# A change to a kernel

A Trainium2 kernel in raw Bass. Each change is traced through the code before it is run; then its result is given, and at the end why.

## The inputs

From the reference program:

~~~python
D_MODEL = 1024
BATCH = 1
SEQ = 256
DEPTH = 2
CHUNK = 64
Q_BLOCK = 128
ROPE_THETA = 500000.0
HEAD_DIM = 64
MLA_HEADS = 8
DIFF_HEADS = 4
FOX_HEADS = 4
D_MIX = (MLA_HEADS + DIFF_HEADS + FOX_HEADS) * HEAD_DIM
MLA_Q_RANK = 384
MLA_KV_RANK = 256
MLA_NOPE = 64
MLA_ROPE = 32
MLA_V = HEAD_DIM
DIFF_QK = HEAD_DIM // 2
DIFF_V = HEAD_DIM
DIFF_ROT = DIFF_QK // 4
DIFF_W = DIFF_HEADS * HEAD_DIM
FOX_W = FOX_HEADS * HEAD_DIM
IN_SPLITS = (MLA_Q_RANK, MLA_KV_RANK, MLA_ROPE,
             DIFF_W, DIFF_W, DIFF_W,
             FOX_W, FOX_W, FOX_W, FOX_HEADS)
IN_COLS = MLA_Q_RANK + MLA_KV_RANK + MLA_ROPE + 3 * DIFF_W + 3 * FOX_W + FOX_HEADS
N_EXPERTS = 16
N_GROUPS = 4
GROUP_SIZE = N_EXPERTS // N_GROUPS
TOP_K = 2
D_EXPERT = 512
DEEPNORM_ALPHA = (2 * DEPTH) ** 0.25
DEEPNORM_BETA = (8 * DEPTH) ** -0.25
LN_EPS = 1e-5
RMS_EPS = 1e-6
NEG_INF = -1e30
F32 = jnp.float32
D_FF = 2816
FFN_RESIDUAL = 0.5
SSD_HEADS = 16
SSD_HEAD_DIM = 64
SSD_GROUPS = 2
WINDOW = 128
def setup_inputs(seed=0):
    out = dict(first_inputs(seed))
    for name, value in second_inputs(seed + 1).items():
        if name != "x":
            out[name + "_2"] = value
    return out
def setup_inputs(seed=0):
    import zlib
    import numpy as np
    out = dict(_drawn_inputs(seed))
    spreads = {}
    factors = {'mla_q_norm_g': 8.0,
     'mla_kv_norm_g': 3.213,
     'diff_lam_k1': 3.323,
     'diff_subln_g': 2.715,
     'mem_norm_2': 7.332,
     'mem_knorm_2': 8.0,
     'ssd_conv_b_2': 3.858,
     'attn_bqkv_2': 4.569,
     'attn_qnorm_2': 7.84,
     'attn_knorm_2': 8.0,
     'attn_sinks_2': 18.825,
     'attn_bo_2': 4.142,
     'xattn_norm_2': 8.0,
     'xattn_qnorm_2': 8.0}
    for name, (base, spread) in spreads.items():
        noise = np.random.default_rng([zlib.crc32(name.encode()), seed]).standard_normal(out[name].shape)
        drawn = base * np.exp(spread * noise) if base else spread * noise
        out[name] = jnp.asarray(drawn.astype(out[name].dtype))
    for name, factor in factors.items():
        out[name] = (out[name] * factor).astype(out[name].dtype)
    return out
~~~

## The kernel

This version passes the check below. Parts that the changes do not touch are left out, as marked.

~~~python
from collections import Counter, namedtuple
from contextlib import ExitStack
import math
import numpy as np
import concourse.bass as bass
from concourse import mybir
F32 = mybir.dt.float32
F32R = mybir.dt.float32r
I32 = mybir.dt.int32
ACT = mybir.ActivationFunctionType
ALU = mybir.AluOpType
AXX = mybir.AxisListType.X
D, T, DEPTH, HD = 1024, 256, 2, 64
F, NE, FE = 2816, 16, 512
CW = 2048
NS, NR = 3, 3
SCR = 19240
ALPHA = (2 * DEPTH) ** 0.25
NEG = -1e30
# ... lines 20 to 23 left out
def constants():
# ... lines 25 to 29 left out
    q1 = 128 + p
# ... lines 31 to 38 left out
    out["c16"] = np.tile(np.arange(16, 0, -1), (128, 1))
    out["half"] = np.full((128, 8), -0.5)
    return out
# ... lines 42 to 47 stand in the diff
    t = np.arange(256)
    bands = np.zeros((128, 2, 4, 256))
    for w in range(4):
        n = 2 << w
        for s in range(2):
            si = s * 128 + p
            d = t[None, :] - si[:, None]
# ... lines 55 to 67 stand in the diff
        out[name] = (at, a.shape[1])
        at += a.shape[1]
    return out, at
# ... lines 71 to 87 left out
    at = 0
# ... lines 89 to 94 left out
    return sum(c for _, c in ROWS[stage])
# ... lines 96 to 99 left out
        per = CW // w
        kt = K // 128
        for k0 in range(0, kt, per):
            out.append((n0, w, k0, min(per, kt - k0)))
    return out
def pack_moving(W):
    K, N = W.shape
    return [W[k0 * 128:(k0 + n) * 128, n0:n0 + w].reshape(n, 128, w).transpose(1, 0, 2).reshape(-1)
            for n0, w, k0, n in plan_moving(K, N)]
# ... lines 109 to 111 left out
    return np.stack([g, u], axis=1).reshape(-1)
# ... lines 113 to 136 left out
STREAM += [("mem_wkv", sizes_moving(D, 2 * D)), ("ffn10", [CW] * len(plan_gated(F // 128))),
           ("ssd_xbc", [CW] * 6), ("ssd_z", sizes_moving(D, D + 16)), ("pool_in", sizes_moving(D, D)),
           ("pool_w", [CW]), ("out_pool", sizes_moving(D, D)), ("out_ssd", sizes_moving(D, D)),
# ... lines 140 to 145 stand in the diff
        out[f"w_in{l}"] = pack_moving(i["w_in"][l])
        out[f"uq{l}"] = pack_moving(i["mla_w_uq"][l])
        out[f"ukv{l}"] = pack_moving(i["mla_w_ukv"][l])
# ... lines 149 to 160 left out
    even, odd = x[:, 0::2].reshape(D, 768), x[:, 1::2].reshape(D, 768)
    out["ssd_xbc"] = [pack_pair(even, odd, f) for f in range(6)]
    pw = i["pool_w_2"][0].reshape(4, 2, 128, 2, 128)
# ... lines 164 to 170 stand in the diff
    f = np.float32
    out = {"const": np.concatenate(list(constants().values()), axis=1).astype(f)}
    for n, a in late_constants().items():
# ... lines 174 to 181 left out
    for l in range(DEPTH):
# ... lines 183 to 186 left out
        out[f"row_ln2{l}"] = np.concatenate([i["ln2_g"][l], i["ln2_b"][l]])
        out[f"row_xat{l}"] = i["xattn_qnorm_2"][l]
# ... lines 189 to 195 stand in the diff
    out["mem"] = i["mem_2"][0]
    out["pos"] = np.ascontiguousarray(i["positions"].reshape(2, 128).T)
    out["router"] = np.ascontiguousarray(i["router_w"].reshape(8, 128, 16).transpose(1, 0, 2).reshape(128, 128))
    return out
Mark = namedtuple("Mark", "sem value")
# ... lines 201 to 206 left out
class Clerk:
# ... lines 208 to 214 left out
    def tick(self, *keys, sem=None, by=1):
        sem = sem or self.name
        self.n[sem] += by
        for key in keys:
            self.K.at[key] = Mark(sem, self.n[sem])
        return self.K.sem[sem], by
# ... lines 221 to 223 left out
    def need(self, *keys):
        out = []
        for key in keys:
            if key is None or self.dry:
                continue
            if isinstance(key, list):
                out += self.need(*key)
                continue
            sem, value = key if isinstance(key, Mark) else self.K.at[key]
            if value > self.seen.get(sem, 0):
                self.seen[sem] = value
                out.append((self.K.sem[sem], value))
        return out
    def end(self, stage):
        self.K.at["end", stage, self.name] = self.last
# ... lines 239 to 243 left out
def ends(stage):
    return [("end", stage, e) for e in ENGINES]
# ... lines 246 to 249 left out
        after = Counter(c.n)
# ... lines 251 to 289 left out
    for _ in woven(steps, width):
        pass
def bc(ap, axis, n):
    ap = ap.unsqueeze(axis)
    shape = list(ap.shape)
    shape[axis] = n
    return ap.broadcast_to(shape)
def r3(ap, b):
    return ap.rearrange("p (a b) -> p a b", b=b)
PAIRS = [(0, 1), (2, 3)]
class Kernel:
    def __init__(self, nc, ctx, d):
        self.nc, self.d = nc, d
        def sb(name, n, dt=F32):
            return ctx.enter_context(nc.sbuf_tensor(name, [128, n], dt))
        self.stage = [sb(f"stage{i}", CW) for i in range(NS)]
        self.hi = [sb(f"hi{i}", CW, F32R) for i in range(NR)]
        self.lo = [sb(f"lo{i}", CW, F32R) for i in range(NR)]
        self.thi = sb("thi", 8 * T, F32R)
        self.tlo = sb("tlo", 8 * T, F32R)
        self.ahi = sb("ahi", 4 * T, F32R)
        self.alo = sb("alo", 4 * T, F32R)
        self.X = sb("X", 2 * D)
        self.gb_ = sb("gb_", 2 * D)
# ... lines 314 to 316 left out
        self.maskr = sb("maskr", 640, F32R)
        self.identr = self.maskr[:, 0:128]
# ... lines 319 to 324 stand in the diff
                 "d_const", "d_x", "d_rw", "d_row", "d_ln", "d_late", "d_out")
        self.sem = {n: ctx.enter_context(nc.semaphore("s_" + n)) for n in names}
        self.at = {}
        self.ident = self.c("ident")
# ... lines 329 to 351 left out
    def row(self, stage, name):
        a, b = row_at(stage, name)
        return self.rows[:, a:b]
    def x(self, tt):
        return self.X[:, tt * D:(tt + 1) * D]
    def room(self, at, n, count=None):
# ... lines 358 to 363 stand in the diff
        if i >= NS:
            for w in c.need(("hi", i - NS, 1), ("lo", i - NS, 1)):
                s.wait_ge(*w)
        s.dma_start(self.stage[i % NS][:, :n], src).then_inc(*c.tick(("ld", i), sem=f"ld{i % NS}", by=16))
    def split_act(self, a, c):
# ... lines 369 to 373 left out
        for p, (x, y) in enumerate(((0, n // 2), (n // 2, n))):
            for w in c.need(("ld", i), ("used", i - NR) if i >= NR else None):
                a.wait_ge(*w)
            a.activation(self.hi[i % NR][:, x:y], self.stage[i % NS][:, x:y], ACT.Copy).then_inc(
                *c.tick(("hi", i, p), sem="hi"))
# ... lines 379 to 389 left out
                *c.tick(("lo", i, p), sem="lo"))
    def pieces(self, c, name, Kd, N):
        kt = Kd // 128
        turn = 0
        for n0, w, k0, n in plan_moving(Kd, N):
# ... lines 395 to 397 left out
    def moving_pe(self, t, c, S, name, Kd, N, ready, free, src=None, turned=False):
        thi, tlo = src or (self.thi, self.tlo)
        kt = Kd // 128
        turn = 0
        for n0, w, k0, n in plan_moving(Kd, N):
# ... lines 403 to 422 left out
            if early:
# ... lines 424 to 427 left out
                m.then_inc(*c.tick(("used", i), *([(S, name, "mm", turn, tt) for tt in range(2)] if full else []),
                                   sem="used"))
# ... lines 430 to 432 left out
            else:
                part(range(n), range(2)).then_inc(*c.tick(("used", i), sem="used"))
            yield
            turn += full
    def pair_pe(self, t, c, S, name, f, bank, ready, free, turned=False):
        i = c.chunk(name)
        hi, lo = self.hi[i % NR], self.lo[i % NR]
        for x in c.need(("hi", i, 1), ("lo", i, 1), free, None if turned else ready):
            t.wait_ge(*x)
        def part(s, ks):
# ... lines 443 to 450 left out
        if turned:
            for k in range(0, 8, 2):
                for x in c.need(ready[k // 2]):
                    t.wait_ge(*x)
                part(0, (k, k + 1))
# ... lines 456 to 465 stand in the diff
                for tt in range(2):
# ... lines 467 to 477 stand in the diff
                a.activation(hi[:, k0 * T:(k0 + kk) * T], bank[:, :kk * T], ACT.Copy).then_inc(
                    *c.tick((S, tag, "hi", n)))
            else:
# ... lines 481 to 492 stand in the diff
                sl = slice(k0 * T, (k0 + kk) * T)
                v.tensor_tensor(lo[:, sl], bank[:, :kk * T], hi[:, sl].bitcast(F32), ALU.subtract).then_inc(
                    *c.tick((S, tag, "lo", n)))
            else:
                for j in range(kk):
                    sl = slice((k0 + j) * T, (k0 + j + 1) * T)
                    v.scalar_tensor_tensor(lo[:, sl], bank[:, j * T:(j + 1) * T], self.vec(scale, k0 + j),
                                           hi[:, sl].bitcast(F32), ALU.mult, ALU.subtract).then_inc(
                        *c.tick((S, tag, "lo", n)))
    @staticmethod
    def turned(S, tag, kts=8):
        return [(S, tag, "lo", n) for n in range((kts + 1) // 2)]
    def ln_dve(self, v, c, S, src, ready, ln):
        st = [self.st[:, tt * 32:(tt + 1) * 32] for tt in range(2)]
        for tt in range(2):
            for h in range(2):
                for w in c.need(ready):
                    v.wait_ge(*w)
                v.bn_stats(st[tt][:, h * 6:(h + 1) * 6], src[tt][:, h * 512:(h + 1) * 512]).then_inc(*c.tick())
            for w in c.need(c.last):
                v.wait_ge(*w)
            v.bn_aggr(st[tt][:, 12:14], st[tt][:, 0:12]).then_inc(*c.tick())
# ... lines 515 to 517 left out
        for tt in range(2):
# ... lines 519 to 528 left out
        st = [self.st[:, tt * 32:(tt + 1) * 32] for tt in range(2)]
        for tt in range(2):
# ... lines 531 to 554 left out
        for tt in range(2):
            self.rms_act(a, c, S, ("n", tt), src[tt], 1, D, ready[tt], 64 + 8 * tt, junk)
    def rms_x_dve(self, v, c, S, src, out):
        for tt in range(2):
# ... lines 559 to 564 left out
        for tt in range(2):
# ... lines 566 to 573 left out
    def heads_pe(self, t, c, S, tag, src, n, width, ready, banks, free):
        for m, part in enumerate(self.blocks(n)):
            bank = self.bank[banks[m % len(banks)]]
            for w in c.need(ready, (S, tag, "ev", m - len(banks)) if m >= len(banks) else free[m]):
                t.wait_ge(*w)
            for j, (i, tt) in enumerate(part):
                ins = t.transpose(bank[0:width, j * 128:(j + 1) * 128], src(tt, i), self.ident)
            ins.then_inc(*c.tick((S, tag, "tp", m)))
    def heads_act(self, a, c, S, tag, n, width, dst, banks, p0=0, free=None):
        for m, part in enumerate(self.blocks(n)):
            if m % 2 == 0:
                for w in c.need((S, tag, "tp", m), free):
                    a.wait_ge(*w)
                i0 = part[0][0] * T
                a.activation(dst[p0:p0 + width, i0:i0 + len(part) * 128],
                             self.bank[banks[m % len(banks)]][0:width, :len(part) * 128], ACT.Copy).then_inc(
                    *c.tick((S, tag, "ev", m)))
    def heads_dve(self, v, c, S, tag, n, width, dst, banks, p0=0, free=None):
        for m, part in enumerate(self.blocks(n)):
            if m % 2:
                for w in c.need((S, tag, "tp", m), free):
                    v.wait_ge(*w)
                i0 = part[0][0] * T
                v.tensor_copy(dst[p0:p0 + width, i0:i0 + len(part) * 128],
                              self.bank[banks[m % len(banks)]][0:width, :len(part) * 128]).then_inc(
                    *c.tick((S, tag, "ev", m)))
    def heads(self, S, tag, n):
        return [(S, tag, "ev", m) for m in range(len(self.blocks(n)))]
    @staticmethod
    def parts(n):
        def one(u):
            for p in range(4):
                order.append((u, p))
                yield
            order.append((u, 4))
        order = []
        interleave([one(u) for u in range(n)], 2)
        return order
    def attention_pe(self, t, c, S, units, ready, free, sc, pt):
        for u, p in self.parts(len(units)):
            unit = units[u]
            H, nk = len(unit["heads"]), unit["nk"]
            per, nt, dv = 512 // nk, nk // 128, unit["dv"]
# ... lines 617 to 623 stand in the diff
                        t.matmul(bank[:, :hb * nk], self.identr, bc(unit["mask"], 1, hb), start=True, stop=False)
                    m = unit["scores"](t, bank[:, (j % per) * nk:(j % per + 1) * nk], unit["heads"][j],
                                       j % per == per - 1 or j == H - 1)
                m.then_inc(*c.tick((S, "scores", u)))
# ... lines 628 to 650 left out
    def attention_dve(self, v, c, S, units, pt, st2=None):
        for u, p in self.parts(len(units)):
            unit = units[u]
            H, nk = len(unit["heads"]), unit["nk"]
            per, nt, dv, scale = 512 // nk, nk // 128, unit["dv"], unit["scale"]
            c0 = 96 + 80 * (u % 2)
            m, s, x, b = (self.st[:, c0 + 16 * i:c0 + 16 * i + H] for i in range(4))
            if p == 1:
# ... lines 659 to 666 left out
                if "shift" in unit:
                    v.scalar_tensor_tensor(m, m, scale, unit["shift"], ALU.mult, ALU.add).then_inc(*c.tick())
                    for w in c.need(c.last):
                        v.wait_ge(*w)
                    v.tensor_tensor(b, unit["shift"], m, ALU.subtract).then_inc(*c.tick((S, "bias", u)))
                elif "sink" in unit:
                    v.scalar_tensor_tensor(m, m, scale, unit["sink"], ALU.mult, ALU.max).then_inc(*c.tick())
                    for w in c.need(c.last):
                        v.wait_ge(*w)
                    v.tensor_tensor(x, unit["sink"], m, ALU.subtract).then_inc(*c.tick())
                    v.tensor_scalar(b, m, -1.0, None, ALU.mult).then_inc(*c.tick((S, "bias", u)))
                else:
                    v.tensor_scalar(b, m, -scale, None, ALU.mult).then_inc(*c.tick((S, "bias", u)))
            elif p == 3:
                if "sink" in unit:
                    for w in c.need((S, "expx", u)):
# ... lines 683 to 687 left out
                if "lam" in unit:
                    for w in c.need(c.last):
                        v.wait_ge(*w)
                    v.tensor_scalar(s[:, 1:H:2], s[:, 1:H:2], unit["lam"], None, ALU.mult).then_inc(*c.tick())
# ... lines 692 to 696 left out
            elif p == 4:
                hp = 512 // dv
                for i in range((H + hp - 1) // hp):
                    hb = min(hp, H - i * hp)
                    ps = r3(self.bank[6 + (u + i) % 2][:, :hb * dv], dv)
                    rr = bc(s[:, i * hp:i * hp + hb], 2, dv)
                    for w in c.need((S, "pv", u, i), c.last):
                        v.wait_ge(*w)
                    if "lam" in unit:
                        o8 = r3(st2[:, (u % 2) * 512:(u % 2) * 512 + hb * dv], dv)
                        v.tensor_tensor(o8, ps, rr, ALU.mult).then_inc(*c.tick())
                        for w in c.need(c.last):
                            v.wait_ge(*w)
                        v.tensor_tensor(r3(unit["out"], dv), o8[:, 0:hb:2, :], o8[:, 1:hb:2, :], ALU.subtract).then_inc(
                            *c.tick((S, "o", u)))
                    else:
                        v.tensor_tensor(r3(unit["out"], dv)[:, i * hp:i * hp + hb, :], ps, rr, ALU.mult).then_inc(
                            *c.tick((S, "o", u)))
                if "then" in unit:
                    unit["then"](v, c, "dve", (S, "o", u))
    def attention_act(self, a, c, S, units, sc, pt):
        for u, p in self.parts(len(units)):
            unit = units[u]
            H, nk, scale = len(unit["heads"]), unit["nk"], unit["scale"]
            per, nt = 512 // nk, nk // 128
            c0 = 96 + 80 * (u % 2)
            s, x, b = (self.st[:, c0 + 16 * i:c0 + 16 * i + H] for i in (1, 2, 3))
            if p == 2:
                for j in range(H):
                    for w in c.need((S, "bias", u), [(S, "pT", u - 2, n) for n in range(units[u - 2]["nb"])] if u > 1 else None):
                        a.wait_ge(*w)
                    ps = self.bank[PAIRS[u % 2][j // per]][:, (j % per) * nk:(j % per + 1) * nk]
# ... lines 729 to 742 left out
    def gated_pe(self, t, c, S, name, plan, ready, turned, free4, free0, aside=None):
# ... lines 744 to 770 left out
    def gated_act(self, a, c, S, name, plan, at, gate=False, aside=None):
# ... lines 772 to 795 left out
    def gated_dve(self, v, c, S, name, plan, at, gate=False, aside=None):
# ... lines 797 to 813 left out
    def add_dve(self, v, c, S, name, pair_turn, bias=None):
        turn, n0, w, full = pair_turn
# ... lines 816 to 818 left out
        for tt in range(2):
# ... lines 820 to 829 left out
        for _ in self.pieces(c, name, D, D):
# ... lines 831 to 834 left out
    def rms_turn_act(self, a, c, S, before, gain, at):
        xn, junk = self.room(at, D, 2), self.room(at + 2 * D, D)
        self.rms_x_act(a, c, S, [self.x(0), self.x(1)], self.xs(before), junk)
        self.turn_act(a, c, S, "n", 8, scale=gain)
    def rms_turn_dve(self, v, c, S, before, gain, at):
        xn = self.room(at, D, 2)
        self.rms_x_dve(v, c, S, [self.x(0), self.x(1)], xn)
        self.turn_dve(v, c, S, "n", 8, scale=gain)
    def rms_turn_pe(self, t, c, S, at, free):
        xn = self.room(at, D, 2)
        self.turn_pe(t, c, S, "n", lambda tt: xn[tt], 8, self.normed(S), free)
    def begin_act(self, a, c):
        for _ in range(NR - 1):
# ... lines 848 to 853 left out
        for _ in range(NR - 1):
# ... lines 855 to 865 left out
        at = q_at + 4096
        att = self.room(at, 4096)
        qT, kT = self.room(at + 4096, 8 * T), self.room(at + 6144, 8 * T)
# ... lines 869 to 876 left out
        proj, q, kf, vv, att, qT, kT, fqT, fkT, o, y = self.mixer_rooms()
        col = lambda tt, i: self.col(proj, tt, i)
# ... lines 879 to 884 left out
            def scores(t, out, h, last):
                fox = kw.get("fox")
                m = t.matmul(out, qT_[p0:p1, h * T + tt * 128:h * T + tt * 128 + 128], kT_[p0:p1, h * T:h * T + nk],
                             start=False, stop=last and not fox)
                if fox:
                    m = t.matmul(out, lb[0][:, h * 128:(h + 1) * 128], self.zto[:, 128:128 + nk], start=False,
                                 stop=last and tt == 0)
                    if tt:
                        m = t.matmul(out, lb[1][:, h * 128:(h + 1) * 128], self.zto[:, 0:256], start=False, stop=last)
                return m
# ... lines 895 to 897 left out
        def vals(src, h0, two=1):
            return lambda j, k: src(k)[:, (h0 + j // two) * 64:(h0 + j // two + 1) * 64]
        units = []
        for tt, hs in ((0, range(8)), (1, range(4)), (1, range(4, 8))):
# ... lines 902 to 904 left out
        for tt in (0, 1):
            units.append(unit(tt, list(range(4)), 768, 384, fkT, fqT, 0, 64, scale=0.125, shift=cum[tt], fox=True,
                              v=vals(lambda k: col(k, 8), 0)))
        for tt, hs in ((0, range(8)), (1, range(4)), (1, range(4, 8))):
# ... lines 909 to 912 left out
        for tt in range(2):
# ... lines 914 to 929 left out
        S, before = f"mix{l}", "in" if l == 0 else f"moe{l - 1}"
        proj, q, kf, vv, att, qT, kT, fqT, fkT, o, y = self.mixer_rooms()
        col = lambda tt, i: self.col(proj, tt, i)
# ... lines 933 to 936 left out
        for i, _ in enumerate(self.moving_pe(t, c, S, w_in, D, IN_COLS, self.turned(S, "x"), [(None, None)] * 2,
                                             turned=True)):
# ... lines 939 to 947 left out
        for _ in self.moving_pe(t, c, S, uq, 384, 768, self.turned(S, "q", 3), [evs[4], evs[3]], (self.ahi, self.alo), turned=True):
# ... lines 949 to 953 left out
        for _ in self.moving_pe(t, c, S, ukv, 256, 1024, self.turned(S, "kv", 2),
                                [[(S, uq, "ev", turn, tt) for tt in range(2)] for turn in range(2)], turned=True):
# ... lines 956 to 976 left out
        for _ in self.moving_pe(t, c, S, w_out, D, D, self.turned(S, "o"), [(None, None)] * 2, turned=True):
# ... lines 978 to 980 left out
        S, before = f"mix{l}", "in" if l == 0 else f"moe{l - 1}"
        proj, q, kf, vv, att, qT, kT, fqT, fkT, o, y = self.mixer_rooms()
# ... lines 983 to 996 left out
        for i, (turn, n0, w, full) in enumerate(self.pieces(c, w_in, D, IN_COLS)):
# ... lines 998 to 1014 left out
        for turn, n0, w, full in self.pieces(c, uq, 384, 768):
# ... lines 1016 to 1023 left out
        both = self.st[:, 0:8]
# ... lines 1025 to 1029 left out
        a.activation(both, both, ACT.Exp, scale=-1.0).then_inc(*c.tick())
        for w in c.need(c.last):
            a.wait_ge(*w)
        a.activation(both, both, ACT.Ln, bias=1.0).then_inc(*c.tick((S, "lln")))
        for turn, n0, w, full in self.pieces(c, ukv, 256, 1024):
# ... lines 1035 to 1049 left out
        for _ in self.pieces(c, w_out, D, D):
# ... lines 1051 to 1073 left out
        for tt in range(2):
# ... lines 1075 to 1105 left out
        S, before = f"mix{l}", "in" if l == 0 else f"moe{l - 1}"
        proj, q, kf, vv, att, qT, kT, fqT, fkT, o, y = self.mixer_rooms()
        col = lambda tt, i: self.col(proj, tt, i)
        R = lambda n: self.row("mla", n)
# ... lines 1110 to 1133 left out
        for i, (turn, n0, w, full) in enumerate(self.pieces(c, w_in, D, IN_COLS)):
# ... lines 1135 to 1166 left out
        for _ in self.pieces(c, uq, 384, 768):
# ... lines 1168 to 1170 left out
        for tt in range(2):
# ... lines 1172 to 1175 left out
        both, tmp = self.st[:, 0:8], self.st[:, 16:24]
        lb = [proj[tt][:, 0:512] for tt in range(2)]
        for tt in range(2):
# ... lines 1179 to 1189 left out
        for tt in range(2):
            v.tensor_scalar(r3(lb[tt], 128), bc(lf[tt], 2, 128), -8.0, None, ALU.mult).then_inc(*c.tick((S, "lb")))
        for turn, n0, w, full in self.pieces(c, ukv, 256, 1024):
# ... lines 1193 to 1211 left out
        for turn, n0, w, full in self.pieces(c, w_out, D, D):
# ... lines 1213 to 1223 left out
        S, before = f"mix{l}", "in" if l == 0 else f"moe{l - 1}"
        proj, q, kf, vv, att, qT, kT, fqT, fkT, o, y = self.mixer_rooms()
        for w in c.need(ends(before)):
            g.wait_ge(*w)
        for tt in range(2):
# ... lines 1229 to 1238 left out
        R = {"es": self.room(0, 2048), "xT": self.room(2048, 8 * T), "mm": self.room(4096, D, 2)}
# ... lines 1240 to 1255 left out
        S, R = f"moe{l}", self.moe_rooms(l)
# ... lines 1257 to 1266 left out
        for tt in range(2):
# ... lines 1268 to 1287 left out
        S, R = f"moe{l}", self.moe_rooms(l)
# ... lines 1289 to 1334 left out
        S, R = f"moe{l}", self.moe_rooms(l)
# ... lines 1336 to 1347 left out
        b4, h1, h2 = r3(bi, 2), r3(g1, 2), r3(g2, 2)
# ... lines 1349 to 1427 left out
        for turn, n0, w, full in self.pieces(c, "mem_wkv", D, 2 * D):
# ... lines 1429 to 1441 left out
        S, R = f"moe{l}", self.moe_rooms(l)
# ... lines 1443 to 1454 left out
        S, R = f"moe{l}", self.moe_rooms(l)
# ... lines 1456 to 1458 left out
        for tt in range(2):
# ... lines 1460 to 1472 left out
        S, R = f"moe{l}", self.moe_rooms(l)
# ... lines 1474 to 1481 left out
        S, R = f"moe{l}", self.moe_rooms(l)
# ... lines 1483 to 1496 left out
        for tt in range(2):
# ... lines 1498 to 1504 left out
        S, R = f"moe{l}", self.moe_rooms(l)
# ... lines 1506 to 1510 left out
        S, R = f"moe{l}", self.moe_rooms(l)
# ... lines 1512 to 1530 left out
        def turn(f):
            for w in c.need((V, "val", f)):
                t.wait_ge(*w)
            t.transpose(self.bank[4 + f % 4][:, 2 * C:3 * C], R["val"][f % 4], self.ident).then_inc(*c.tick((V, "tp", f)))
# ... lines 1535 to 1617 left out
        def turn(f):
            for w in c.need((V, "tp", f), (V, "down", f - 4 - f % 2) if f >= 4 else None, (V, "alo", f - 4) if f >= 4 else None):
                a.wait_ge(*w)
            a.activation(self.ahi[:, (f % 4) * T:(f % 4) * T + C], self.bank[4 + f % 4][:, 2 * C:3 * C],
                         ACT.Copy).then_inc(*c.tick((V, "ahi", f)))
# ... lines 1623 to 1661 left out
        def turn(f):
            for w in c.need((V, "ahi", f)):
                v.wait_ge(*w)
            v.tensor_tensor(self.alo[:, (f % 4) * T:(f % 4) * T + C], self.bank[4 + f % 4][:, 2 * C:3 * C],
                            self.ahi[:, (f % 4) * T:(f % 4) * T + C].bitcast(F32), ALU.subtract).then_inc(*c.tick((V, "alo", f)))
# ... lines 1667 to 1710 left out
    FFN = {"ffn10": ("ffn1_norm0", "moe1"), "ffn20": ("ffn2_norm0", "cross0"),
# ... lines 1712 to 1789 left out
    def head_scaled(self, v, c, S, tag, x, H, w, gain, col, rows, *done):
        r = self.st[:, col + H:col + 2 * H]
        for y in c.need((S, tag, "r"), c.last):
            v.wait_ge(*y)
        v.tensor_tensor(r3(x, w), r3(x, w), bc(r, 2, w), ALU.mult).then_inc(*c.tick())
        for y in c.need(c.last, rows):
            v.wait_ge(*y)
        v.tensor_tensor(r3(x, w), r3(x, w), bc(gain, 1, H), ALU.mult).then_inc(*c.tick(*done))
# ... lines 1798 to 1801 left out
        def scores(tt):
            def f(t, out, h, last):
                for n in range(2):
                    i = 2 * h + n
                    m = t.matmul(out, qT[:, i * T + tt * 128:i * T + tt * 128 + 128], self.memk[:, i * T:(i + 1) * T],
                                 start=(n == 0), stop=(n == 1))
                return m
            return f
# ... lines 1810 to 1860 left out
    def cross_dve(self, v, c, l):
# ... lines 1862 to 1867 left out
        def scaled(n):
            for tt in range(2):
                self.head_scaled(v, c, S, ("q", n, tt), q[tt][:, n * 512:(n + 1) * 512], 2, 256, self.row("xat", "qn"),
                                 96 + 8 * n + 32 * tt, (S, "rows"), (S, "qn", n, tt))
# ... lines 1872 to 1886 left out
    def cross_pool(self, g, c, l):
        S = f"cross{l}"
        self.rms_x_pool(g, c, S)
        for n in range(2):
            for tt in range(2):
# ... lines 1892 to 1918 stand in the diff
    def strip(qkv, n, tt):
# ... lines 1920 to 1949 stand in the diff
                                turned=True):
            pass
# ... lines 1952 to 1962 stand in the diff
                self.rms_act(a, c, S, ("q", n, tt), x, H, 64, (S, "wqkv", "ev", n, tt), col, junk)
        for i, _ in enumerate(self.pieces(c, "wqkv", D, 1536)):
# ... lines 1965 to 1987 stand in the diff
                self.rms_dve(v, c, S, ("q", n, tt), H, 64, 1e-6, col)
# ... lines 1989 to 1996 stand in the diff
            if full:
                for tt in range(2):
                    for x in c.need((S, "wqkv", "mm", turn, tt), (S, "rows")):
                        v.wait_ge(*x)
                    v.tensor_tensor(qkv[tt][:, n0:n0 + w], self.bank[PAIRS[turn % 2][tt]][:, :w], bias[:, n0:n0 + w],
                                    ALU.add).then_inc(*c.tick((S, "wqkv", "ev", turn, tt)))
            if i in (1, 3):
# ... lines 2004 to 2014 stand in the diff
            self.add_dve(v, c, S, "wo", p, self.row("swa", "bo"))
        c.end(S)
# ... lines 2017 to 2026 stand in the diff
        R = {"xr": self.room(0, D, 2), "xd": self.room(2 * D, D), "z": self.room(3 * D, D, 2),
             "cv": self.room(5 * D, 12 * T)}
# ... lines 2029 to 2040 left out
    def ssd_pe(self, t, c):
# ... lines 2042 to 2044 left out
        free = self.freed("ffn10")
        self.rms_turn_pe(t, c, S, 0, free[4:])
        ready = self.turned(S, "n")
# ... lines 2048 to 2514 left out
    def sync(self, s, c, out):
# ... lines 2516 to 2524 left out
        for l in range(DEPTH):
# ... lines 2526 to 2528 left out
            if l == 0:
                s.dma_start(self.pos, self.d["pos"]).then_inc(*c.tick("pos", sem="d_late", by=16))
# ... lines 2531 to 2536 left out
            s.dma_start(R["es"][0:16, :], self.d["esel"]).then_inc(*c.tick((M, "esel"), sem="d_late", by=16))
            if l == DEPTH - 1:
                for tt in range(2):
                    s.dma_start(R["mm"][tt], self.d["mem"][tt * 128:(tt + 1) * 128, :]).then_inc(
                        *c.tick("mem", sem="d_x", by=16))
# ... lines 2542 to 2545 left out
        s.dma_start(self.rows[:, 640:640 + 8 * T], self.d["bands"]).then_inc(*c.tick(("ssd", "bands"), sem="d_late", by=16))
        self.upto(s, c, "xwq0")
# ... lines 2548 to 2554 stand in the diff
        for tt in range(2):
            for w in c.need(("ffn21", "x", tt)):
                s.wait_ge(*w)
            s.dma_start(out[tt * 128:(tt + 1) * 128, :], self.x(tt)).then_inc(*c.tick(("out", tt), sem="d_out", by=16))
        for w in c.need(("out", 1)):
            s.wait_ge(*w)
def program(nc, d, out):
    with ExitStack() as ctx:
        K = Kernel(nc, ctx, d)
# ... lines 2564 to 2569 left out
        with nc.Block() as block:
            @block.sync
            def _(s):
                K.sync(s, Clerk(K, "sp", False), out)
            @block.tensor
            def _(t):
                K.tensor(t, Clerk(K, "pe", False))
            @block.vector
            def _(v):
                K.vector(v, Clerk(K, "dve", False))
            @block.scalar
            def _(a):
# ... lines 2582 to 2597 left out
~~~

## The check

Each version is built for the chip and then run in the instruction-level simulator with its race detector on. The run must end, and the outputs must be finite and agree with the reference within bounds. A version can fail by a data race, a semaphore race, a deadlock, NaN or inf, wrong values, a read of memory that it has not written, or a refusal by the build. The simulator fills memory that was never written with NaN and refuses most reads of bytes that still belong to an earlier tile.

## Change 1, to the kernel above

~~~diff
--- before.py
+++ after.py
@@ -42,6 +42,9 @@
 def mask_constants():
     c = constants()
     return np.concatenate([c["ident"], c["mchunk"], c["mframe"]], axis=1)
+def parts(x):
+    hi = (np.asarray(x, np.float32).view(np.uint32) & 0xFFFFF000).view(np.float32)
+    return hi, x - hi
 def late_constants():
     p = np.arange(128)
     k = np.arange(256)
@@ -55,13 +58,22 @@
             cnt = np.minimum(t + 1, n)
             bands[:, s, w, :] = ((d >= 0) & (d < n)) / cnt[None, :] - (d == 0)
     dist = (128 + p)[:, None] - k[None, :]
-    slopes = 2.0 ** (-8.0 * (np.arange(16) + 1) / 16)
-    ali = np.where((dist >= 0) & (dist < 128), 0.0, NEG)[:, None, :] - slopes[None, :, None] * dist[:, None, :]
-    ali = np.where(ali > 0.5 * NEG, 8.0 * ali, NEG)
+    window = np.where((dist >= 0) & (dist < 128), 0.0, NEG)
+    slopes = (8.0 * 2.0 ** (-8.0 * (np.arange(16) + 1) / 16)).astype(np.float32).astype(np.float64)
+    ali = np.zeros((128, 4, 256))
+    aliq = np.zeros((128, 2, 128))
+    for h in range(16):
+        at, i = 64 * (h // 2 % 2) + 32 * (h % 2), h // 4
+        near = (slopes[h] * (k - 128.0)).astype(np.float32)
+        ali[at, i], ali[at + 1, i] = parts(near)
+        for j, piece in enumerate(parts(np.full(256, -slopes[h], np.float32))):
+            ali[at + 2 + j, i] = piece
+        aliq[at:at + 2, h % 2], aliq[at + 2:at + 4, h % 2] = 1.0, p[None, :]
+    alibi = np.concatenate([window, aliq.reshape(128, -1), ali.reshape(128, -1)], axis=1)
     e = np.zeros((128, 16, 128))
     for i in range(16):
         e[i, i, :] = 1.0
-    return {"esel": e.reshape(128, -1)[:16], "bands": bands.reshape(128, -1), "alibi": ali.reshape(128, -1)}
+    return {"esel": e.reshape(128, -1)[:16], "bands": bands.reshape(128, -1), "alibi": alibi}
 def layout(parts):
     at, out = 0, {}
     for name, a in parts.items():
@@ -140,6 +152,9 @@
            ("xwq0", sizes_moving(D, D)), ("xwo0", sizes_moving(D, D)), ("ffn20", [CW] * len(plan_gated(F // 128))),
            ("ffn11", [CW] * len(plan_gated(F // 128))), ("wqkv", sizes_moving(D, 1536)), ("wo", sizes_moving(D, D)),
            ("xwq1", sizes_moving(D, D)), ("xwo1", sizes_moving(D, D)), ("ffn21", [CW] * len(plan_gated(F // 128)))]
+def strips(w):
+    q = w[..., :D].reshape(*w.shape[:-1], 4, 2, 2, HD)
+    return np.concatenate([np.swapaxes(q, -3, -2).reshape(*w.shape[:-1], D), w[..., D:]], axis=-1)
 def pack_weights(i):
     out = {}
     for l in range(DEPTH):
@@ -164,7 +179,7 @@
     out["pool_w"] = [pw.transpose(2, 0, 3, 1, 4).reshape(-1)]
     out["out_ssd"] = pack_moving(i["even_out_proj_2"][0][:1024])
     out["out_pool"] = pack_moving(i["even_out_proj_2"][0][1024:])
-    out["wqkv"] = pack_moving(i["attn_wqkv_2"][0])
+    out["wqkv"] = pack_moving(strips(i["attn_wqkv_2"][0]))
     out["wo"] = pack_moving(i["attn_wo_2"][0])
     return {n: np.concatenate(out[n]) for n, _ in STREAM}
 def pack_small(i):
@@ -189,7 +204,7 @@
     out["row_moe"] = i["router_bias"]
     out["row_lnin"] = np.concatenate([i["ln_in_g"], i["ln_in_b"]])
     out["row_ssd"] = np.concatenate([i["ssd_dt_bias_2"][0], i["ssd_a_log_2"][0], i["ssd_d_2"][0]])
-    out["row_swa"] = np.concatenate([i["attn_bqkv_2"][0], i["attn_qnorm_2"][0], i["attn_knorm_2"][0],
+    out["row_swa"] = np.concatenate([strips(i["attn_bqkv_2"][0]), i["attn_qnorm_2"][0], i["attn_knorm_2"][0],
                                      i["attn_sinks_2"][0], i["attn_bo_2"][0]])
     out["row_mem"] = i["mem_knorm_2"]
     out["x"] = i["x"][0]
@@ -319,6 +334,7 @@
         self.st = sb("st", 288)
         self.small = sb("small", 100)
         self.scr = sb("scr", SCR)
+        self.scr_r = nc.alloc_sbuf_tensor_at("scr_r", [128, SCR], F32R, offset=nc.sbuf_base - 4 * SCR)
         self.rw = self.rows[:, row_len("swa") - 128:row_len("swa")]
         self.bank = [ctx.enter_context(nc.psum_tensor(f"bank{i}", [128, 512], F32)) for i in range(8)]
         names = ("pe", "act", "dve", "pool", "hi", "lo", "used", *(f"ld{i}" for i in range(NS)),
@@ -358,6 +374,8 @@
         if count is None:
             return self.scr[:, at:at + n]
         return [self.scr[:, at + i * n:at + (i + 1) * n] for i in range(count)]
+    def round_room(self, at, n):
+        return self.scr_r[:, at:at + n]
     def load(self, s, c, i):
         name, at, n = self.chunks[i]
         src = self.d[name][at:at + 128 * n].rearrange("(p c) -> p c", p=128)
@@ -456,10 +474,10 @@
         else:
             part(0, range(8))
         part(1, range(8)).then_inc(*c.tick(("used", i), (S, "prod", f), sem="used"))
-    def turn_pe(self, t, c, S, tag, src, kts, ready, free):
+    def turn_pe(self, t, c, S, tag, src, kts, ready, free, b0=4):
         for n, k0 in enumerate(range(0, kts, 2)):
             kk = min(2, kts - k0)
-            bank = self.bank[4 + n % 4]
+            bank = self.bank[b0 + n % 4]
             for w in c.need(ready, free[n]):
                 t.wait_ge(*w)
             for j in range(kk):
@@ -467,11 +485,11 @@
                     m = t.transpose(bank[:, j * T + tt * 128:j * T + tt * 128 + 128],
                                     src(tt)[:, (k0 + j) * 128:(k0 + j + 1) * 128], self.ident)
             m.then_inc(*c.tick((S, tag, "tp", n)))
-    def turn_act(self, a, c, S, tag, kts, scale=None, free=None, hi=None):
-        hi = hi or self.thi
+    def turn_act(self, a, c, S, tag, kts, scale=None, free=None, hi=None, b0=4):
+        hi = self.thi if hi is None else hi
         for n, k0 in enumerate(range(0, kts, 2)):
             kk = min(2, kts - k0)
-            bank = self.bank[4 + n % 4]
+            bank = self.bank[b0 + n % 4]
             for w in c.need((S, tag, "tp", n), free):
                 a.wait_ge(*w)
             if scale is None:
@@ -481,12 +499,12 @@
                 for j in range(kk):
                     a.activation(hi[:, (k0 + j) * T:(k0 + j + 1) * T], bank[:, j * T:(j + 1) * T], ACT.Copy,
                                  scale=self.vec(scale, k0 + j)).then_inc(*c.tick((S, tag, "hi", n)))
-    def turn_dve(self, v, c, S, tag, kts, scale=None, free=None, hi=None, lo=None):
-        hi = hi or self.thi
-        lo = lo or self.tlo
+    def turn_dve(self, v, c, S, tag, kts, scale=None, free=None, hi=None, lo=None, b0=4):
+        hi = self.thi if hi is None else hi
+        lo = self.tlo if lo is None else lo
         for n, k0 in enumerate(range(0, kts, 2)):
             kk = min(2, kts - k0)
-            bank = self.bank[4 + n % 4]
+            bank = self.bank[b0 + n % 4]
             for w in c.need((S, tag, "hi", n), free):
                 v.wait_ge(*w)
             if scale is None:
@@ -617,7 +635,9 @@
             if p == 0:
                 for w in c.need(ready, (S, "exp", u - 2) if u > 1 else free[u]):
                     t.wait_ge(*w)
-                for j in range(H):
+                if "banked" in unit:
+                    m = unit["banked"](t, [self.bank[b] for b in PAIRS[u % 2]], unit["heads"])
+                for j in range(H if "scores" in unit else 0):
                     bank = self.bank[PAIRS[u % 2][j // per]]
                     if "mask" in unit and j % per == 0:
                         hb = min(per, H - j)
@@ -1892,27 +1912,50 @@
                 self.rms_pool(g, c, S, ("q", n, tt), 2, 96 + 8 * n + 32 * tt)
         c.end(S)
     def swa_rooms(self):
-        ali = self.room(0, 16 * T)
-        junk, qkv = self.room(4096, 64), self.room(4160, 1536, 2)
-        qT, kT, att = self.room(7232, 8 * T), self.room(9280, 2 * T), self.room(9792, D, 4)
-        return ali, junk, qkv, qT, kT, att, [self.gb_[:, 0:D], self.gb_[:, D:2 * D]]
+        R = {"qkv": self.room(0, 1536, 2), "raw": self.room(3072, 1536), "junk": self.room(3072, 64),
+             "att": self.room(6144, D, 4)}
+        fixed = self.round_room(4608, 1536)
+        R["fixed"], R["window"], R["aliq"], R["alik"] = fixed, fixed[:, 0:256], fixed[:, 256:512], fixed[:, 512:1536]
+        at = 6144 + 4096
+        R["n"] = at
+        R["kd"] = self.room(3136, 512, 2)
+        R["qh"], R["ql"] = self.round_room(at, 8 * T), self.round_room(at + 8 * T, 8 * T)
+        R["o"] = [self.gb_[:, 0:D], self.gb_[:, D:2 * D]]
+        return R
     def swa_units(self):
-        ali, junk, qkv, qT, kT, att, o = self.swa_rooms()
-        ali3 = r3(ali, T)
+        R = self.swa_rooms()
+        qkv, o = R["qkv"], R["o"]
         def scores(tt):
-            def f(t, out, h, last):
-                nk = 128 * (tt + 1)
-                t.matmul(out, self.ident, ali3[:, h, 256 - nk:], start=True, stop=False)
-                p0, i, k = h // 8 * 64, h % 8, h // 4 % 2
-                return t.matmul(out, qT[p0:p0 + 64, i * T + tt * 128:i * T + tt * 128 + 128],
-                                kT[p0:p0 + 64, k * T:k * T + nk], start=False, stop=True)
+            nk = 128 * (tt + 1)
+            per = 512 // nk
+            def f(t, banks, heads):
+                low, high = heads[0::4] + heads[1::4], heads[2::4] + heads[3::4]
+                for n in range(len(heads) // 4):
+                    for b, part in enumerate(((low, high), (high, low))[n]):
+                        two[b] = [h for h in part if (h - heads[0]) // per == b]
+                        at = (two[b][0] - heads[0]) % per * nk
+                        t.matmul(banks[b][:, at:at + 2 * nk], self.identr, bc(R["window"][:, 256 - nk:256], 1, 2),
+                                 start=True, stop=False)
+                    for x, y in ((R["aliq"], R["alik"]), (R["qh"], self.ahi), (R["qh"], self.alo), (R["ql"], self.ahi)):
+                        for j in range(2):
+                            for b in range(2):
+                                h, p0 = two[b][j], 64 * (two[b][j] // 2 % 2)
+                                at = (h - heads[0]) % per * nk
+                                strip = (2 * (h // 4) + h % 2) * T + tt * 128
+                                if x is R["aliq"]:
+                                    strip = h % 2 * 128
+                                k0 = h // 4 * T + (256 - nk if x is R["aliq"] else 0)
+                                m = t.matmul(banks[b][:, at:at + nk], x[p0:p0 + 64, strip:strip + 128],
+                                             y[p0:p0 + 64, k0:k0 + nk], start=False, stop=(x is R["ql"] and j == 1))
+                return m
+            two = [None, None]
             return f
         units = []
         for tt, n in ((0, 8), (1, 4)):
             for h0 in range(0, 16, n):
                 units.append(dict(
                     tt=tt, heads=list(range(h0, h0 + n)), nk=128 * (tt + 1), nb=n * (tt + 1) // 4, dv=64, scale=0.125,
-                    scores=scores(tt), sink=self.row("swa", "sink")[:, h0:h0 + n], out=o[tt][:, h0 * 64:(h0 + n) * 64],
+                    banked=scores(tt), sink=self.row("swa", "sink")[:, h0:h0 + n], out=o[tt][:, h0 * 64:(h0 + n) * 64],
                     v=lambda j, k, h0=h0: qkv[k][:, 1280 + (h0 + j) // 4 * 64:1280 + (h0 + j) // 4 * 64 + 64]))
         return units
     @staticmethod
@@ -1920,30 +1963,20 @@
         return qkv[tt][:, n * 512:n * 512 + (512 if n < 2 else 256)], 8 if n < 2 else 4, (96 + 16 * n if n < 2 else 160) + 32 * tt
     def swa_pe(self, t, c):
         S, before = "swa", "ffn11"
-        ali, junk, qkv, qT, kT, att, o = self.swa_rooms()
+        R = self.swa_rooms()
+        qkv, att, o, kd = R["qkv"], R["att"], R["o"], R["kd"]
         free = self.freed(before)
-        self.rms_turn_pe(t, c, S, 4096, free[4:])
-        c.end((S, "n"))
-        for w in c.need(ends((S, "n"))):
-            t.wait_ge(*w)
-        def turn(up, free):
-            self.heads_pe(t, c, S, ("h", up), lambda tt, i: qkv[tt][:, (8 * up + i) * 64:(8 * up + i + 1) * 64], 8, 64,
-                          [(S, "qn", up, tt) for tt in range(2)], (4, 5, 6, 7), free)
-        for i, _ in enumerate(self.moving_pe(t, c, S, "wqkv", D, 1536, self.turned(S, "n"), [free[0:2], free[2:4]],
-                                             turned=True)):
-            if i == 3:
-                turn(0, [None] * 4)
-        h1 = self.heads(S, ("h", 1), 8)
-        turn(1, self.heads(S, ("h", 0), 8))
-        kready = [(S, "qn", 2, tt) for tt in range(2)]
-        for up in range(2):
-            self.heads_pe(t, c, S, ("k", up),
-                          lambda tt, i: qkv[tt][:, 1024 + (2 * up + i) * 64:1024 + (2 * up + i + 1) * 64],
-                          2, 64, kready, (4,), [(S, ("k", 0), "ev", 0) if up else h1[0]])
-        self.attention_pe(t, c, S, self.swa_units(),
-                          [h1, self.heads(S, ("h", 0), 8), (S, ("k", 1), "ev", 0), (S, "alibi")],
-                          [[(S, "wqkv", "ev", 2, tt) for tt in range(2)], [(S, "wqkv", "ev", 1, tt) for tt in range(2)],
-                           [(S, ("k", 1), "ev", 0), h1[1]], h1[2:4]], att[0:2], att[2:4])
+        self.rms_turn_pe(t, c, S, R["n"], free[4:])
+        n_lo = self.turned(S, "n")
+        for i, _ in enumerate(self.moving_pe(t, c, S, "wqkv", D, 1536, n_lo, [free[0:2], free[2:4]], turned=True)):
+            if i == 4:
+                self.turn_pe(t, c, S, "q0", lambda tt: qkv[tt][:, 0:512], 4, [(S, "qn", 0, tt) for tt in range(2)], n_lo[0:2])
+        self.turn_pe(t, c, S, "q1", lambda tt: qkv[tt][:, 512:1024], 4, [(S, "qn", 1, tt) for tt in range(2)], n_lo[2:4], b0=6)
+        self.turn_pe(t, c, S, "k", lambda tt: kd[tt], 4, [(S, "qn", 2, tt) for tt in range(2)], self.turned(S, "q0", 4))
+        q1, k = self.turned(S, "q1", 4), self.turned(S, "k", 4)
+        self.attention_pe(t, c, S, self.swa_units(), [q1, k, (S, "fixed")],
+                          [[(S, "wqkv", "ev", 2, tt) for tt in range(2)], [(S, "wqkv", "ev", 1, tt) for tt in range(2)], k, q1],
+                          att[0:2], att[2:4])
         pt = [(S, "pt", 5, 0), (S, "pt", 5, 1)]
         self.turn_pe(t, c, S, "o", lambda tt: o[tt], 8, (S, "o", 5), pt + [(S, "o", 5)] * 2)
         for _ in self.moving_pe(t, c, S, "wo", D, D, self.turned(S, "o"), [[(S, "exp", 4)] * 2, [(S, "exp", 5)] * 2],
@@ -1952,11 +1985,12 @@
         c.end(S)
     def swa_act(self, a, c):
         S, before = "swa", "ffn11"
-        ali, junk, qkv, qT, kT, att, o = self.swa_rooms()
-        self.rms_turn_act(a, c, S, before, "mix_norm1", 4096)
-        c.end((S, "n"))
-        for w in c.need(ends((S, "n"))):
+        R = self.swa_rooms()
+        qkv, junk, att = R["qkv"], R["junk"], R["att"]
+        self.rms_turn_act(a, c, S, before, "mix_norm1", R["n"])
+        for w in c.need((S, "alibi")):
             a.wait_ge(*w)
+        a.activation(R["fixed"], R["raw"], ACT.Copy).then_inc(*c.tick((S, "fixed")))
         def norm(n):
             for tt in range(2):
                 x, H, col = self.strip(qkv, n, tt)
@@ -1965,23 +1999,20 @@
             self.split_act(a, c)
             if i in (1, 3):
                 norm(i // 2)
-            if i == 3:
-                self.heads_act(a, c, S, ("h", 0), 8, 64, qT, (4, 5, 6, 7))
+            if i == 4:
+                self.turn_act(a, c, S, "q0", 4, hi=R["qh"])
         norm(2)
-        self.heads_act(a, c, S, ("h", 1), 8, 64, qT, (4, 5, 6, 7), p0=64)
-        for up in range(2):
-            self.heads_act(a, c, S, ("k", up), 2, 64, kT, (4,), p0=64 * up)
+        self.turn_act(a, c, S, "q1", 4, hi=R["qh"][:, 4 * T:], b0=6)
+        self.turn_act(a, c, S, "k", 4, hi=self.ahi)
         self.attention_act(a, c, S, self.swa_units(), att[0:2], att[2:4])
         self.turn_act(a, c, S, "o", 8)
         self.add_act(a, c, "wo")
         c.end(S)
     def swa_dve(self, v, c):
         S, before = "swa", "ffn11"
-        ali, junk, qkv, qT, kT, att, o = self.swa_rooms()
-        self.rms_turn_dve(v, c, S, before, "mix_norm1", 4096)
-        c.end((S, "n"))
-        for w in c.need(ends((S, "n"))):
-            v.wait_ge(*w)
+        R = self.swa_rooms()
+        qkv, att = R["qkv"], R["att"]
+        self.rms_turn_dve(v, c, S, before, "mix_norm1", R["n"])
         def norm(n):
             for tt in range(2):
                 x, H, col = self.strip(qkv, n, tt)
@@ -1989,8 +2020,18 @@
         def scaled(n):
             for tt in range(2):
                 x, H, col = self.strip(qkv, n, tt)
-                self.head_scaled(v, c, S, ("q", n, tt), x, H, 64, self.row("swa", "qn" if n < 2 else "kn"), col, None,
-                                 (S, "qn", n, tt))
+                self.head_scaled(v, c, S, ("q", n, tt), x, H, 64, self.row("swa", "qn"), col, None, (S, "qn", n, tt))
+        def doubled():
+            for tt in range(2):
+                x, H, col = self.strip(qkv, 2, tt)
+                r = self.st[:, col + H:col + 2 * H]
+                for w in c.need((S, ("q", 2, tt), "r"), (S, "fixed")):
+                    v.wait_ge(*w)
+                v.tensor_tensor(r3(x, 64), r3(x, 64), bc(r, 2, 64), ALU.mult).then_inc(*c.tick())
+                for w in c.need(c.last):
+                    v.wait_ge(*w)
+                v.tensor_tensor(R["kd"][tt].rearrange("p (h s d) -> p h s d", s=2, d=64), bc(r3(x, 64), 2, 2),
+                                bc(bc(self.row("swa", "kn"), 1, 2), 1, H), ALU.mult).then_inc(*c.tick((S, "qn", 2, tt)))
         bias = self.row("swa", "bqkv")
         for i, (turn, n0, w, full) in enumerate(self.pieces(c, "wqkv", D, 1536)):
             self.split_dve(v, c)
@@ -2004,11 +2045,12 @@
                 norm(i // 2)
             if i in (2, 4):
                 scaled(i // 2 - 1)
-            if i == 3:
-                self.heads_dve(v, c, S, ("h", 0), 8, 64, qT, (4, 5, 6, 7))
+            if i == 4:
+                self.turn_dve(v, c, S, "q0", 4, hi=R["qh"], lo=R["ql"])
         norm(2)
-        self.heads_dve(v, c, S, ("h", 1), 8, 64, qT, (4, 5, 6, 7), p0=64)
-        scaled(2)
+        self.turn_dve(v, c, S, "q1", 4, hi=R["qh"][:, 4 * T:], lo=R["ql"][:, 4 * T:], b0=6)
+        doubled()
+        self.turn_dve(v, c, S, "k", 4, hi=self.ahi, lo=self.alo)
         self.attention_dve(v, c, S, self.swa_units(), att[2:4])
         self.turn_dve(v, c, S, "o", 8)
         for p in self.pieces(c, "wo", D, D):
@@ -2017,10 +2059,9 @@
     def swa_pool(self, g, c):
         S = "swa"
         self.rms_x_pool(g, c, S)
-        c.end((S, "n"))
         for n in range(3):
             for tt in range(2):
-                _, H, col = self.strip(self.swa_rooms()[2], n, tt)
+                _, H, col = self.strip(self.swa_rooms()["qkv"], n, tt)
                 self.rms_pool(g, c, S, ("q", n, tt), H, col)
         c.end(S)
     def ssd_rooms(self):
@@ -2548,7 +2589,7 @@
         self.rows_load(s, c, "xat", "row_xat0", ends("ssd"), ("cross0", "rows"))
         self.upto(s, c, "wqkv")
         self.rows_load(s, c, "swa", "row_swa", ends("ffn11"), ("swa", "rows"))
-        s.dma_start(self.room(0, 16 * T), self.d["alibi"]).then_inc(*c.tick(("swa", "alibi"), sem="d_late", by=16))
+        s.dma_start(self.swa_rooms()["raw"], self.d["alibi"]).then_inc(*c.tick(("swa", "alibi"), sem="d_late", by=16))
         self.upto(s, c, "xwq1")
         self.rows_load(s, c, "xat", "row_xat1", ends("swa"), ("cross1", "rows"))
         self.upto(s, c, None)
~~~

### Trace

1. Hunks in diff order.
 - `parts(x)`: splits a float32 into its top bits and the rest.
 - `late_constants`: `alibi` becomes window 256 + aliq 256 + alik 1024 = 1536 columns.
 - `strips`: permutes Q heads in the `wqkv` weights and in `row_swa`'s bias.
 - `scr_r`: F32R view over `scr`; `round_room` slices it.
 - `turn_pe/act/dve`: gain `b0`; `hi or` becomes `is None`.
 - `attention_pe`: calls `unit["banked"]`.
 - `swa_rooms`, `swa_units`: new layout and scores.
 - `swa_pe/act/dve/pool`: the `(S, "n")` barrier goes, `heads_*` become `turn_*`, `fixed` and `doubled` appear.
 - `sync`: the alibi DMA lands in `raw`.

2. Layout in scr columns: qkv 0–3072, raw 3072–4608, junk 3072–3136, kd 3136–4160, fixed 4608–6144, att 6144–10240. `n` = 10240: xn 10240–12288, its junk 12288–13312. qh 10240–12288, ql 12288–14336. The end is below SCR = 19240. The DMA of 1536 columns fits `raw` exactly.

3. Does `scr_r` lie on `scr`? It is made directly after `sb("scr", SCR)`, at `nc.sbuf_base - 4 * SCR`; 4·19240 = 76960 bytes, a multiple of 32. If `sbuf_base` is the running allocation top, the view coincides with `scr`. The allocator is not printed, so nothing shown contradicts this. No SBUF allocation follows in the printed lines.

4. Is the head permutation consistent? `reshape(4,2,2,HD)` with a swap puts head h at slot (h//4)·4 + (h%2)·2 + (h//2%2). Its 128-column block is 2(h//4)+h%2 and its half is h//2%2. The scores use `strip = (2 * (h // 4) + h % 2) * T` and `p0 = 64 * (h // 2 % 2)`, which agrees. Head 6: block 2, p0 = 64. The gain is per dimension, and sinks and V stay in head order, as do the output columns.

5. Is the ALiBi product right? For head h, rows at, at+1 of alik hold the pieces of 8·slope·(k−128) against ones; rows at+2, at+3 hold the pieces of −8·slope against p. The sum is −8·slope·(128+p−k), the old value. The 64-row contraction for h=1 (at=32) uses aliq slot 1, whose rows 0–3 are zero, so head 0's rows in the same alik block add nothing. For tt=0, nk=128 starts at column 128, giving p−k'. For tt=1 it starts at 0. All rows of the constant are written, zeros included, so no NaN is read.

6. Bank walk, tt=0, heads 0–7, per=4. n=0: bank 0 gets heads 0,1 at 0–256; bank 1 gets 6,7 at 256–512. n=1: bank 0 gets 2,3 at 256; bank 1 gets 4,5 at 0. Each pair opens with a window matmul, `start=True`, N=256. The second start clears the bank's bits, but heads 0,1 are already finished and the Trainium skill's PSUM page says only bits are cleared, not data. tt=1, heads 4: bank 0 heads 0,1, bank 1 heads 2,3, N=512, one start each.

7. Do row tiles collide? Within n=0, bank 0 takes p0=0 and bank 1 p0=64; n=1 reverses them. Adjacent matmuls of different row tiles therefore hit different banks; between reversals come full-128-row window matmuls, which occupy both row tiles' rows. The next row-64 write to bank 0 follows that same-bank full-height matmul.

8. K path. kd is (head, 2, 64), so each 128-block turned gives head i on both partition halves; `ahi[:, h//4*T…]` matches, four blocks in 4T columns. `doubled` has operands [128,4,2,64]: three free dims per tensor, which fits the three-pattern layout. It writes kd after waiting on `(S, "fixed")`, so raw has been read. Its x read is ordered by `r`, which follows the ACT statistics and hence the evacuation. A `c.last` wait separates the multiply from the kd write.

9. With the barrier removed, is xn overwritten early? ACT writes qh in `turn_act "q0"` after waiting on q0's tp; it had already waited on every `(S,"n","tp")` in the first turn. DVE writes ql after `(S,"q0","hi")`, which follows ACT's own junk writes. qkv is first written after `(S,"rows")`, whose load waits on `ends("ffn11")`. raw follows the same wait on the sync queue, and fixed follows raw.

10. PSUM reuse. q0 uses banks 4,5 after `n_lo[0:2]`; q1 banks 6,7 after `n_lo[2:4]`; k banks 4,5 after q0's lo. Attention frees: pair 0 by ev 2, pair 1 by ev 1, then k and q1 for 4–7. A DVE lo mark follows the ACT hi read of the same bank. For score operands `q1`, `k`, `fixed`, the q0 results precede q1's on both ACT and DVE. `ahi` and `alo` are rewritten only behind a PE tp, after ffn11's matmuls.

11. Deadlock around q0? Pieces are i=0..5 (three turns of two). DVE's `scaled(0)` is at i=2, before PE's wait at i=4. PE issues piece 4 before the q0 transposes; the ACT and DVE turns come after their i=4 splits. The splits appear to run two chunks ahead, so piece 4 is already split.

12. The new ACT wait on `(S, "alibi")` stands before the piece loop; formerly PE met it after all of wqkv. The DMA follows `upto("wqkv")`. If `upto` loaded all six chunks, the sixth would need the third's split, which ACT would do only in its loop: a cycle. If it stops a few chunks into wqkv, there is none. The body of `upto` is left out, so this remains an unknown and no finding.

13. Precision and legality: all score operands are F32R, produced by ACT.Copy or a DVE subtract writing F32R views; qh·kh + qh·kl + ql·kh keeps nearly full precision. The window's −1e30 only needs to dominate. Operands start at partition 0 or 64, legal row tiles.

14. No printed line yields a certain fault. The riskiest access is the reuse of xn's and its junk's bytes by qh and ql, closed by `c.need((S, tag, "tp", n), free)` and the `hi` wait. The remaining doubts are the early alibi wait and the view's offset. A pass is the forecast.

Verdict before the run: it passes the check (chance of passing: 75 in 100).

### Result

The version failed with a data race.

~~~text
PsumBankConflict: PSUM bank conflict (core 0): PE WRITE(bank0) and the earlier PE WRITE(bank0) both use PSUM bank 0, partitions 0-31, and nothing orders them: the earlier instruction is PE instruction #11280 and engine PE is only synchronized with PE instructions through #11263. PSUM collision: two Tensor Engine matmuls from different row tiles (stationary operands at SBUF partitions 0 and 64, tiling mode 64x128) write the same PSUM bank quadrant (partitions 0-127 and 0-127) without ordering. The PE array runs different row tiles of one tiling mode concurrently; on trn2 this is NRT error 1004 (PSUM_COLLISION) at 4 or more fp32 columns per matmul and silently wrong sums at 1-2 columns.
Prior Instruction I-22237 :  PE Matmult out=[dt.float32@bank0_set+128:[[512, 128], [1, 128]]] in=[dt.float32r@ahi_set:[[1024, 64], [1, 128]], dt.float32r@scr_r_49_set+12544:[[19240, 64], [1, 128]]] start_tensor_calc=False stop_tensor_calc=True tile_size=(64, 128) tile_position=(0, 0) 
Current Instruction I-22241 :  PE Matmult out=[dt.float32@bank0_set+256:[[512, 128], [1, 128]]] in=[dt.float32r@scr_r_49_set+1236608:[[19240, 64], [1, 128]], dt.float32r@scr_r_49_set+1236224:[[19240, 64], [1, 128]]] start_tensor_calc=False stop_tensor_calc=False tile_size=(64, 128) tile_position=(64, 0) 
~~~

## Trying a fix

Both instructions write bank 0. I-22237, PE #11280, is head 1's final `ql`/`ahi` matmul at column 128, row tile 0. I-22241 is head 2's `aliq`/`alik` matmul at column 256, row tile 64. Between them stand one bank 1 matmul and two window matmuls. Counting back 16 from #11280 gives the unit's first window matmul, #11264. PE is ordered only through #11263, hence by the wait before `unit["banked"]`. The change set this off with `((low, high), (high, low))[n]`: both halves' heads share each bank in an eight-head unit, without a wait at the reversal. A repair must make PE wait for the first half's completion. Doing it there keeps score positions and head order; bank 1 has the same slip. Four-head units never reverse.

~~~diff
--- before.py
+++ after.py
@@ -637,5 +637,5 @@
                     t.wait_ge(*w)
                 if "banked" in unit:
-                    m = unit["banked"](t, [self.bank[b] for b in PAIRS[u % 2]], unit["heads"])
+                    m = unit["banked"](t, c, [self.bank[b] for b in PAIRS[u % 2]], unit["heads"])
                 for j in range(H if "scores" in unit else 0):
                     bank = self.bank[PAIRS[u % 2][j // per]]
@@ -1929,7 +1929,11 @@
             nk = 128 * (tt + 1)
             per = 512 // nk
-            def f(t, banks, heads):
+            def f(t, c, banks, heads):
                 low, high = heads[0::4] + heads[1::4], heads[2::4] + heads[3::4]
                 for n in range(len(heads) // 4):
+                    if n:
+                        m.then_inc(*c.tick(("swa", "reversal", heads[0])))
+                        for w in c.need(("swa", "reversal", heads[0])):
+                            t.wait_ge(*w)
                     for b, part in enumerate(((low, high), (high, low))[n]):
                         two[b] = [h for h in part if (h - heads[0]) // per == b]
~~~

The last matmul of the first half follows both banks' earlier writes, so waiting on its increment orders them before either bank changes row tile. Only the two eight-head units gain one increment and one wait each. PE has already issued the counted increment, so no cycle arises, and later PE increments follow the wait. Memory use is unchanged. The main risk is another fault behind this one, in the new K layout or the fixed operands. Chance of passing: 85 in 100.

The patched version passed the check.

The run confirms that the wait between n=0 and n=1 removes the report and that no further fault appears in the check; the patched version was not run on a chip. The patch cures the fault for both banks in the eight-head units. "A repair must make PE wait for the first half's completion" is too narrow: keeping each bank on one row tile would also do.

## Why change 1 failed

The Trainium skill's PSUM page gives the rule, and the message agrees with it: two matmuls from different row tiles of one tiling mode may not write the same bank and quadrant unordered.

Before the change, `p0 = h // 8 * 64` gave every head of a unit the same row tile, and the `(S, "exp", u - 2)` wait stood before a pair of banks was written again.

Chip harm is unclear: the unsynchronized collision is real on trn2, but whether a full-height matmul between the two separates them was not run.

The trace in hindsight. Step 7 went wrong. It asked the right question and found the reversal, then closed it with "The next row-64 write to bank 0 follows that same-bank full-height matmul." It assumed that the window matmul orders the two row tiles. The PSUM page quotes the vendor that it is "up to software to ensure synchronization between them".

The TensorE page has matmuls start and complete in program order, yet the PSUM page reports the collision between row tiles as measured, so queue order was no answer.

Step 14's "No printed line yields a certain fault" rested on step 7 and fell with it. Step 12's open doubt about the early alibi wait did not decide the first run, since the scores were reached and they need `fixed`. The patched version passed with that wait unchanged.

To carry over. When matmuls are packed by row tile, list for each PSUM bank and quadrant the row tiles that write it. Where two different row tiles of one tiling mode write the same bank and quadrant, PE must wait for the earlier tile's last matmul there to complete before the later tile writes. An intervening full-height matmul did not count as an ordering for this checker.
